# A change to a kernel

A Trainium2 kernel in Tile. Each change is traced through the code before it is run; then its result is given, and at the end why.

## The inputs

From the reference program:

~~~python
D_MODEL = 1024
BATCH = 1
SEQ = 128
DEPTH = 2
DEC_BATCH = 1
DEC_SEQ = 256
PAST_LEN = 128
GRID_W = 64
N_MIXERS = 2
N_REC = (DEPTH + 1) // 2
N_ATT = DEPTH // 2
HEAD_DIM = 128
N_HEADS = D_MODEL // HEAD_DIM
N_KV_HEADS = 2
GROUP = N_HEADS // N_KV_HEADS
QKV_DIM = (N_HEADS + 2 * N_KV_HEADS) * HEAD_DIM
ROPE_THETA = 10000.0
Q_BLOCK = 128
D_RNN = D_MODEL
LRU_BLOCKS = 16
LRU_BLOCK_W = D_RNN // LRU_BLOCKS
CONV_W = 4
LRU_C = 8.0
D_FF = 2816
N_SUB = 3
EPS = 1e-6
kernel_name = "hybrid_rglru_gqa_prefix_diffusion_step"
F32 = jnp.float32
_drawn_inputs = setup_inputs
def setup_inputs(seed: int = 0) -> dict:
    key = jax.random.key(seed)
    ks = jax.random.split(key, 26)
    def nrm(k, shape, s):
        return jax.random.normal(k, shape, F32) * s
    u = jax.random.uniform(ks[15], (N_REC, 2, D_RNN), F32, minval=0.9, maxval=0.999)
    a0 = u ** (1.0 / LRU_C)
    lam = jnp.log(a0) - jnp.log1p(-a0)
    return {
        "x_prompt": nrm(ks[0], (BATCH, SEQ, D_MODEL), 1.0),
        "x_sample": nrm(ks[1], (DEC_BATCH, DEC_SEQ, D_MODEL), 1.0),
        "c": nrm(ks[2], (DEC_BATCH, D_MODEL), 1.0),
        "state_lru": nrm(ks[3], (DEC_BATCH, N_REC, 2, D_RNN), 0.5),
        "cache_k": nrm(ks[4], (DEC_BATCH, N_ATT, PAST_LEN, N_KV_HEADS, HEAD_DIM), 1.0),
        "cache_v": nrm(ks[5], (DEC_BATCH, N_ATT, PAST_LEN, N_KV_HEADS, HEAD_DIM), 1.0),
        "c_ctx": nrm(ks[6], (D_MODEL,), 1.0),
        "mod_w": nrm(ks[7], (DEPTH, D_MODEL, N_SUB * 3 * D_MODEL), 0.5 * D_MODEL ** -0.5),
        "mod_b": nrm(ks[8], (DEPTH, N_SUB * 3 * D_MODEL), 0.02),
        "norm_g": 1.0 + nrm(ks[9], (DEPTH, N_SUB, D_MODEL), 0.02),
        "ffn_w_gu": nrm(ks[10], (DEPTH, 2, D_MODEL, 2 * D_FF), D_MODEL ** -0.5),
        "ffn_w_down": nrm(ks[11], (DEPTH, 2, D_FF, D_MODEL), D_FF ** -0.5),
        "lru_w_in": nrm(ks[12], (N_REC, D_MODEL, 2 * D_RNN), D_MODEL ** -0.5),
        "lru_conv_w": nrm(ks[13], (N_REC, CONV_W, D_RNN), CONV_W ** -0.5),
        "lru_conv_b": nrm(ks[14], (N_REC, D_RNN), 0.01),
        "lru_gate_w": nrm(ks[16], (N_REC, 2, 2, LRU_BLOCKS, LRU_BLOCK_W, LRU_BLOCK_W), LRU_BLOCK_W ** -0.5),
        "lru_gate_b": nrm(ks[17], (N_REC, 2, 2, D_RNN), 0.01),
        "lru_lambda": lam,
        "lru_w_out": nrm(ks[18], (N_REC, D_RNN, D_MODEL), D_RNN ** -0.5),
        "att_w_qkv": nrm(ks[19], (N_ATT, D_MODEL, QKV_DIM), D_MODEL ** -0.5),
        "att_q_g": 1.0 + nrm(ks[20], (N_ATT, HEAD_DIM), 0.02),
        "att_k_g": 1.0 + nrm(ks[21], (N_ATT, HEAD_DIM), 0.02),
        "att_w_o": nrm(ks[22], (N_ATT, N_HEADS * HEAD_DIM, D_MODEL), (N_HEADS * HEAD_DIM) ** -0.5),
        "final_g": 1.0 + nrm(ks[23], (D_MODEL,), 0.02),
    }
def setup_inputs(seed=0):
    import zlib
    import numpy as np
    out = dict(_drawn_inputs(seed))
    spreads = {}
    factors = {'cache_k': 4.985,
     'cache_v': 3.96,
     'lru_gate_b': 8.0,
     'att_q_g': 8.0,
     'att_k_g': 8.032,
     'final_g': 8.371}
    for name, (base, spread) in spreads.items():
        noise = np.random.default_rng([zlib.crc32(name.encode()), seed]).standard_normal(out[name].shape)
        drawn = base * np.exp(spread * noise) if base else spread * noise
        out[name] = __import__('jax').numpy.asarray(drawn.astype(out[name].dtype))
    for name, factor in factors.items():
        out[name] = (out[name] * factor).astype(out[name].dtype)
    return out
~~~

## The kernel

This version passes the check below. Parts that the changes do not touch are left out, as marked.

~~~python
from contextlib import ExitStack, contextmanager
import concourse.bass as bass
import concourse.tile as tile
from concourse import mybir
from concourse.masks import make_identity
from concourse._compat import with_exitstack
F32 = mybir.dt.float32
F32R = mybir.dt.float32r
I32 = mybir.dt.int32
AF = mybir.ActivationFunctionType
ALU = mybir.AluOpType
AX = mybir.AxisListType
PSUM = bass.MemoryType.PSUM
P = 128
D = 1024
KD = D // P
NP = 128
NS = 256
N = NP + NS
DFF = 2816
KF = DFF // P
HD = 128
NH = 8
NKV = 2
EPS = 1e-6
GP = slice(0, NP)
GS = slice(NP, N)
GRP = (GP, GS)
NB = N + 2
ALL = slice(0, N)
AUG = slice(0, NB)
NTM = 72
LH = 6
LKO = 4
HG = "babababa"
DH = False
XD = True
YD = True
GD = True
# ... lines 40 to 45 stand in the diff
for _n, _c in (("mod_b", 144), ("norm_g", 48), ("conv_w", 32), ("conv_b", 8), ("gate_b", 32), ("lam", 16),
               ("state", 16), ("final_g", 8), ("cvec", 16), ("q_g", 1), ("k_g", 1)):
    SM[_n] = (_o, _c)
    _o += _c
SMC = _o
class Net:
    def __init__(self, ctx, tc, a):
        self.tc, self.nc, self.a = tc, tc.nc, a
        nc = self.nc
        E = ctx.enter_context
        self.res = E(tc.tile_pool(name="res", bufs=1))
        self.wp = E(tc.tile_pool(name="wp", bufs=1))
        self.tp = E(tc.tile_pool(name="tp", bufs=1))
        self.sp = E(tc.tile_pool(name="sp", bufs=4))
        self.mm = E(tc.tile_pool(name="mm", bufs=7, space=PSUM))
        self.mi = E(tc.tile_pool(name="mi", bufs=1, space=PSUM))
        r = self.res
        self.X = r.tile([P, KD, N], F32, name="X")
        self.hh = r.tile([P, KD, NB], F32R, name="hh")
        self.hl = r.tile([P, KD, NB], F32R, name="hl")
        self.ident = r.tile([P, P], F32, name="ident")
        self.ones = r.tile([P, P], F32, name="ones")
        self.small = r.tile([P, SMC], F32, name="small")
# ... lines 69 to 73 left out
                    self.mod[l, s, t] = r.tile([P, KD, 2], F32, name=f"m{l}{s}{t}")
        self.fillq = []
        self.last = {}
    def sm(self, name, lo=0, n=None):
        o, c = SM[name]
        return self.small[:, o + lo:o + lo + (c if n is None else n)]
    @contextmanager
    def phase(self):
# ... lines 82 to 92 stand in the diff
    def bank(self):
        return self.mm.tile([P, 512], F32, tag="b", name="b")
    def misc(self):
        return self.mi.tile([P, 512], F32, tag="m", name="m")
    def weights(self, src, cols, dve=False):
        nc = self.nc
        raw = self.wp.tile([P, 1024], F32, tag="raw", name="raw", bufs=3)
        nc.sync.dma_start(raw[:, :cols], src)
        hi = self.wp.tile([P, 1024], F32R, tag="hi", name="hi", bufs=7)
        lo = self.wp.tile([P, 1024], F32R, tag="lo", name="lo", bufs=7)
        if dve:
            nc.vector.tensor_copy(hi[:, :cols], raw[:, :cols])
        else:
            nc.scalar.activation(hi[:, :cols], raw[:, :cols], AF.Copy)
        nc.vector.tensor_tensor(out=lo[:, :cols], in0=raw[:, :cols], in1=hi[:, :cols].bitcast(F32), op=ALU.subtract)
        return hi, lo
    def split(self, hi, lo, src, dve=False):
        if dve:
            self.nc.vector.tensor_copy(hi, src)
        else:
            self.nc.scalar.activation(hi, src, AF.Copy)
        return self.nc.vector.tensor_tensor(out=lo, in0=src, in1=hi.bitcast(F32), op=ALU.subtract)
    def mm3(self, out, lh, ll, rh, rl, start, stop):
        mm = self.nc.tensor.matmul
        first = mm(out, lhsT=lh, rhs=rh, start=start, stop=False)
        mm(out, lhsT=lh, rhs=rl, start=False, stop=False)
        mm(out, lhsT=ll, rhs=rh, start=False, stop=stop)
        return first
    def mmk(self, out, w, wk, k, cols, start, stop, xh=None, xl=None):
        xh = self.hh if xh is None else xh
        xl = self.hl if xl is None else xl
        c = slice(wk * P, wk * P + P)
        return self.mm3(out, w[0][:, c], w[1][:, c], xh[:, k, cols], xl[:, k, cols], start, stop)
    def mod_pe(self, l, n):
        nc = self.nc
        raw = self.wp.tile([P, 1024], F32, tag="raw", name="raw", bufs=3)
        nc.sync.dma_start(raw, self.a["mod_w"][l, n])
        ps = self.misc()
        for k in range(KD):
# ... lines 132 to 150 stand in the diff
        if prev is not None:
            self.tc.add_manual_dep(ins.ins, prev.ins.name,
                                   mybir.DependencyInfo(mybir.DependencyClass.NoSync, mybir.DependencyReason.DATA),
                                   reason="order")
        self.last[key] = ins
        return ins
    def col2(self, ap, n=KD):
        return ap.rearrange("p (k o) -> p k o", o=1).to_broadcast([P, n, 2])
    def mod_end(self, l, s, t, ks=slice(0, KD)):
        nc = self.nc
        m = self.mod[l, s, t][:, ks, :]
        n = ks.stop - ks.start
        b = self.col2(self.sm("mod_b", l * NTM + (s * 3 + t) * KD + ks.start, n), n)
        if t == 1:
            nc.vector.scalar_tensor_tensor(out=m, in0=m, scalar=1.0, in1=b, op0=ALU.add, op1=ALU.add)
            g = self.col2(self.sm("norm_g", (l * 3 + s) * KD + ks.start, n), n)
            nc.vector.tensor_tensor(out=m, in0=m, in1=g, op=ALU.mult)
        else:
            nc.vector.tensor_tensor(out=m, in0=m, in1=b, op=ALU.add)
            if t == 2 and s != 1:
                nc.vector.tensor_scalar(out=m, in0=m, scalar1=0.5, scalar2=None, op0=ALU.mult)
    def fill(self, n):
# ... lines 173 to 183 stand in the diff
        for _ in range(3):
            nc.vector.scalar_tensor_tensor(out=t, in0=y, scalar=-0.5, in1=y, op0=ALU.mult, op1=ALU.mult)
            nc.vector.tensor_tensor(out=t, in0=t, in1=v, op=ALU.mult)
            nc.vector.scalar_tensor_tensor(out=y, in0=t, scalar=1.5, in1=y, op0=ALU.add, op1=ALU.mult)
        return y
    def diag(self, col):
        d = self.sp.tile([P, P], F32, tag="dg", name="dg", bufs=3)
        self.nc.vector.tensor_scalar(out=d, in0=self.ident, scalar1=col, scalar2=None, op0=ALU.mult)
        return d
    def spread(self, out, y, n, key=None):
        for i in range(n):
            d = self.diag(y[:, i:i + 1])
            m = self.nc.tensor.matmul(out[:, i * P:(i + 1) * P], lhsT=self.ones, rhs=d, start=True, stop=True)
            if key:
                self.chain(key, m)
    def square(self, m):
        nc = self.nc
        if m == 0:
            self.acc = self.tp.tile([P, N], F32, tag="acc", name="acc", bufs=2)
        q = self.acc if m == 0 else self.t()
        nc.scalar.activation(q, self.X[:, m, :], AF.Square)
        if m == KD - 1:
            self.sq = q
        elif m:
            nc.vector.tensor_tensor(out=self.acc, in0=self.acc, in1=q, op=ALU.add)
# ... lines 209 to 211 left out
    def stats(self):
        nc = self.nc
        ps = self.misc()
        st = ps[:, N:]
# ... lines 216 to 220 left out
    def norm_end(self):
        self.spread(self.nps, self.ny, 3, "pe")
        self.R = self.tp.tile([P, N], F32, tag="R", name="R", bufs=2)
        self.nc.scalar.activation(self.R, self.nps[:, :N], AF.Copy)
    def pre(self, l, s, k):
        nc = self.nc
        for g in range(2):
            x, G = self.X[:, k, GRP[g]], self.mod[l, s, 1][:, k, g:g + 1]
            hi = self.hh[:, k, GRP[g]]
            nc.scalar.activation(hi, x, AF.Copy, scale=G)
            nc.vector.scalar_tensor_tensor(out=self.hl[:, k, GRP[g]], in0=x, scalar=G, in1=hi.bitcast(F32),
                                           op0=ALU.mult, op1=ALU.subtract)
    def shift_cols(self, l, s, ks=slice(0, KD)):
        self.split(self.hh[:, ks, N:NB], self.hl[:, ks, N:NB], self.mod[l, s, 0][:, ks, :])
    def hgen(self, l, s, k):
        nc = self.nc
        t = self.t()
        G, B = self.mod[l, s, 1], self.mod[l, s, 0]
        if HG[k] == "b":
# ... lines 240 to 242 left out
            for g in range(2):
                b, hi = B[:, k, g:g + 1], self.hh[:, k, GRP[g]]
# ... lines 245 to 252 left out
    def done(self, nxt, m):
        self.square(m)
        if nxt is None:
            if m == KD - 1:
                self.final()
            return
        if m == 0:
            self.shift_cols(*nxt)
        self.pre(*nxt, m)
    def update(self, l, s, m, b):
        for g in range(2):
            x = self.X[:, m, GRP[g]]
            self.nc.vector.scalar_tensor_tensor(out=x, in0=b[:, GRP[g]], scalar=self.mod[l, s, 2][:, m, g:g + 1], in1=x,
                                                op0=ALU.mult, op1=ALU.add)
    def bias(self, b):
        c = self.sp.tile([P, 2], F32, tag="bc", name="bc", bufs=8)
        self.nc.vector.tensor_copy(c, b[:, N:NB])
        return c
    def head(self, l, s, tiles, evac, ko=KD - 2, at=(6, 13)):
        banks = [self.bank() for _ in tiles]
        n = len(tiles)
        order = [(k, i) for k in range(ko) for i in range(n)]
        order += [(k, i) for i in range(n) for k in range(ko, KD)]
        self.last["pe"] = None
        for j, (k, i) in enumerate(order):
            if j == at[0]:
                self.stats()
            if j == at[1]:
                self.norm_end()
            first = self.mmk(banks[i][:, AUG], tiles[i], k, k, AUG, k == 0, k == KD - 1)
            if j <= at[1]:
                self.chain("pe", first)
        for k in range(ko):
            self.hgen(l, s, k)
        for i in range(n):
            evac(i, banks)
        for k in range(ko, KD):
            self.hgen(l, s, k)
    def plain(self, w):
        b = self.bank()
# ... lines 293 to 305 stand in the diff
            x = self.t()
            nc.scalar.activation(x, bg[:, ALL], AF.Silu)
            nc.vector.tensor_tensor(out=x, in0=x, in1=bu[:, ALL], op=ALU.mult)
            finish(j, x)
        def ev(i, banks):
            if i % 2 == 0:
                return
            bg, bu = banks[i - 1], banks[i]
            x, u = self.t(), self.t()
            cg, cu = self.bias(bg), self.bias(bu)
            nc.vector.tensor_tensor(out=x, in0=bg[:, ALL], in1=self.R, op=ALU.mult)
            nc.vector.tensor_tensor(out=u, in0=bu[:, ALL], in1=self.R, op=ALU.mult)
            for g in range(2):
                nc.scalar.activation(x[:, GRP[g]], x[:, GRP[g]], AF.Silu, bias=cg[:, g:g + 1])
# ... lines 320 to 328 stand in the diff
            evac(j, *b2)
            self.fill(fills[0] * (j + 1 - hp) // (KF - hp) - fills[0] * (j - hp) // (KF - hp))
        for m in range(KD):
            ws = [self.weights(dn[l, f, m, :, c:min(c + 1024, DFF)], min(1024, DFF - c)) for c in range(0, DFF, 1024)]
            b = self.bank()
            for k in range(KF):
                c = slice((k % 8) * P, (k % 8) * P + P)
                w = ws[k // 8]
                self.mm3(b[:, ALL], w[0][:, c], w[1][:, c], hid[:, k, :], hid[:, KF + k, :], k == 0, k == KF - 1)
            self.update(l, s, m, b)
            self.done(nxt, m)
            if m < 2:
                self.fill(fills[1] * (m + 1) // 2 - fills[1] * m // 2)
    def out_proj(self, l, src, xh, xl, nxt, B=KD - 2, ko=4):
        tiles = [self.weights(src[m], D) for m in range(B)]
        banks = [self.bank() for _ in range(B)]
        for k in range(ko):
            for w, b in zip(tiles, banks):
                self.mmk(b[:, ALL], w, k, k, ALL, k == 0, False, xh, xl)
        for m, (w, b) in enumerate(zip(tiles, banks)):
            for k in range(ko, KD):
                self.mmk(b[:, ALL], w, k, k, ALL, False, k == KD - 1, xh, xl)
            self.update(l, 1, m, b)
            self.done(nxt, m)
        for m in range(B, KD):
            w = self.weights(src[m], D)
            b = self.bank()
            for k in range(KD):
                self.mmk(b[:, ALL], w, k, k, ALL, k == 0, k == KD - 1, xh, xl)
            self.update(l, 1, m, b)
            self.done(nxt, m)
    def lru_prep(self):
        nc = self.nc
        sp = self.res
        n = 16
        lam = self.sm("lam")
        z = sp.tile([P, n], F32, name="lz")
        q = sp.tile([P, n], F32, name="lq")
        u = sp.tile([P, n], F32, name="lu")
        self.cl = sp.tile([P, n], F32, name="lc")
        self.ncl = sp.tile([P, n], F32, name="lnc")
        V = nc.vector
        V.tensor_scalar(out=z, in0=lam, scalar1=-1.0, scalar2=None, op0=ALU.mult)
        V.tensor_tensor(out=q, in0=z, in1=lam, op=ALU.min)
        V.tensor_scalar(out=u, in0=z, scalar1=0.0, scalar2=None, op0=ALU.max)
        nc.scalar.activation(z, q, AF.Exp)
        V.tensor_scalar(out=q, in0=z, scalar1=2.0, scalar2=None, op0=ALU.add)
        V.reciprocal(out=q, in_=q)
        V.tensor_tensor(out=z, in0=z, in1=q, op=ALU.mult)
        V.tensor_tensor(out=q, in0=z, in1=z, op=ALU.mult)
        c = self.cl
        V.tensor_scalar(out=c, in0=q, scalar1=1.0 / 17, scalar2=1.0 / 15, op0=ALU.mult, op1=ALU.add)
        for i in (13, 11, 9, 7, 5, 3, 1):
            V.tensor_tensor(out=c, in0=c, in1=q, op=ALU.mult)
            V.tensor_scalar(out=c, in0=c, scalar1=1.0 / i, scalar2=None, op0=ALU.add)
        V.tensor_tensor(out=c, in0=c, in1=z, op=ALU.mult)
        V.scalar_tensor_tensor(out=c, in0=c, scalar=2.0, in1=u, op0=ALU.mult, op1=ALU.add)
        V.tensor_scalar(out=c, in0=c, scalar1=8.0, scalar2=None, op0=ALU.mult)
        V.tensor_scalar(out=self.ncl, in0=c, scalar1=-1.0, scalar2=None, op0=ALU.mult)
    def lru(self, nxt):
        nc = self.nc
        V, S = nc.vector, nc.scalar
        a = self.a
        T_ = self.ph.tile
# ... lines 393 to 412 left out
        def conv(k, b, raw=False):
# ... lines 414 to 428 left out
        def gates(k):
# ... lines 430 to 433 left out
            for d in range(2):
                for g in range(2):
                    c = slice(((k % 2) * 4 + d * 2 + g) * P, ((k % 2) * 4 + d * 2 + g + 1) * P)
                    ps = self.bank()
# ... lines 438 to 443 left out
        def decay(k):
            for d in range(2):
                L(tt(k, d), rr(k, d), AF.Tanh, scale=self.cl[:, d * KD + k:d * KD + k + 1])
                L(rr(k, d), rr(k, d), AF.Exp, scale=self.ncl[:, d * KD + k:d * KD + k + 1])
            for d in range(2):
                q = self.t(LP)
                S.activation(q, rr(k, d), AF.Square)
                V.scalar_tensor_tensor(out=tt(k, d), in0=q, scalar=1.0, in1=tt(k, d), op0=ALU.add, op1=ALU.mult)
        def drive(k):
            L(pair(ttt, k, 3), pair(ttt, k, 3), AF.Sqrt)
            V.tensor_tensor(out=pair(ixt, k, 4), in0=pair(ixt, k, 4), in1=pair(ttt, k, 3), op=ALU.mult)
        def scan(k):
            h = []
            for d in range(2):
                o = tt(k, d)[:, :N]
                for g in range(2):
                    src = slice(0, NP) if g == 0 else slice(130, LP)
                    A_, U_, O_ = rr(k, d)[:, src], ix(k, d)[:, src], o[:, GRP[g]]
                    if d:
                        A_, U_, O_ = A_[:, ::-1], U_[:, ::-1], O_[:, ::-1]
                    V.tensor_tensor_scan(out=O_, data0=A_, data1=U_,
                                         initial=self.sm("state", d * KD + k, 1) if g else 0.0,
                                         op0=ALU.mult, op1=ALU.add)
                h.append(o)
                col = NP - 1 if d == 0 else 0
                V.tensor_copy(self.nst[:, d * KD + k:d * KD + k + 1], o[:, col:col + 1])
            V.tensor_tensor(out=xct[:, k, :N], in0=h[0], in1=h[1], op=ALU.add)
        def outy(k):
            y = xct[:, k, :N]
            V.tensor_tensor(out=y, in0=y, in1=gy(k), op=ALU.mult)
# ... lines 474 to 479 stand in the diff
        def xb(k):
            conv(k, self.plain(self.weights(w_in[k], D, DH)))
        def yb(k):
            b = self.plain(self.weights(w_in[KD + k], D, DH))
            if GD:
                V.tensor_copy(gy(k), b[:, :N])
            else:
                S.activation(gy(k), b[:, :N], AF.Copy)
# ... lines 488 to 491 left out
        ops = {"M": mods, "x": xb, "y": yb, "g": gates, "G": gelu, "E": decay, "Q": drive, "S": scan, "O": outy}
        for tok in PROG.split():
            for k in tok[1:]:
                ops[tok[0]](int(k))
        nc.sync.dma_start(a["new_state"], self.nst)
        self.out_proj(0, a["lru_w_out"], yh, yl, nxt)
    def attn(self, nxt):
# ... lines 499 to 508 stand in the diff
        oh, ol = take(KD * N), take(KD * N)
        oh = oh.rearrange("p (k n) -> p k n", n=N)
        ol = ol.rearrange("p (k n) -> p k n", n=N)
# ... lines 512 to 517 stand in the diff
        nc.sync.dma_start(cs, a["rope"])
        nc.sync.dma_start(perm, a["perm"])
        nc.sync.dma_start(ck, a["cache"])
# ... lines 521 to 636 stand in the diff
        for k in range(KD):
            y = self.t()
# ... lines 639 to 685 stand in the diff
def kernel(**inputs):
    import numpy as np
    import concourse.bacc as bacc
    from concourse.bass_utils import run_bass_kernel_spmd
    def arr(n):
        return np.asarray(inputs[n])
    def cols(x):
        return x.reshape(-1, P).T
    def wtiles(w):
        k, n = w.shape[-2:]
        w = w.reshape(w.shape[:-2] + (k // P, P, n // P, P))
        nd = w.ndim
        w = w.transpose(tuple(range(nd - 4)) + (nd - 2, nd - 3, nd - 4, nd - 1))
        return np.ascontiguousarray(w.reshape(w.shape[:-2] + (k,)))
    h = {}
    x = np.concatenate([arr("x_prompt")[0], arr("x_sample")[0]], axis=0)
    h["x"] = np.ascontiguousarray(x.T.reshape(KD, P, N).transpose(1, 0, 2))
    cv = np.stack([arr("c_ctx"), arr("c")[0]], axis=0)
    h["cv"] = np.ascontiguousarray(cv)
    parts = {
# ... lines 706 to 708 left out
        "cvec": cv.reshape(2, KD, P).transpose(2, 1, 0).reshape(P, 2 * KD),
        "q_g": cols(arr("att_q_g")), "k_g": cols(arr("att_k_g")),
    }
    h["small"] = np.ascontiguousarray(np.concatenate([parts[n] for n in SM], axis=1))
    mw = arr("mod_w")
    mod = np.ascontiguousarray(mw.transpose(0, 2, 1).reshape(2, NTM, P, D))
    mod[0, :KD] = wtiles(mw[0, :, :D])
    mod[0, 7 * KD:8 * KD] = wtiles(mw[0, :, 7 * D:8 * D])
    h["mod_w"] = mod
    h["gu"] = wtiles(arr("ffn_w_gu"))
# ... lines 719 to 727 left out
    wq = arr("att_w_qkv")[0]
    h["w_qkv"] = wtiles(wq[:, :10 * P])
    h["w_v"] = np.ascontiguousarray(wq[:, 10 * P:].reshape(2, 4, P, 2 * P).transpose(0, 2, 1, 3).reshape(2, P, D))
    h["w_o"] = wtiles(arr("att_w_o")[0])
# ... lines 732 to 736 left out
    inv = (np.float32(10000.0) ** (-np.arange(nf, dtype=np.float32) / np.float32(nf))).astype(np.float32)
    rope = np.zeros((P, 2, NS), np.float32)
# ... lines 739 to 746 left out
    perm = np.zeros((P, P), np.float32)
# ... lines 748 to 755 left out
    for n, shape in (("y", (KD, P, N)), ("new_state", (P, 16)), ("new_k", (NKV, P, NP)), ("new_v", (NP, 2 * P))):
# ... lines 757 to 763 left out
    st = np.ascontiguousarray(r["out_new_state"].T).reshape(1, 1, 2, D)
# ... lines 765 to 767 left out
~~~

## The check

Each version is built for the chip and then run in the instruction-level simulator with its race detector on. The run must end, and the outputs must be finite and agree with the reference within bounds. A version can fail by a data race, a semaphore race, a deadlock, NaN or inf, wrong values, a read of memory that it has not written, or a refusal by the build. The simulator fills memory that was never written with NaN and refuses most reads of bytes that still belong to an earlier tile. Tile gives a tile its slot at its first write; tiles of one tag take their slots in the order in which the code first writes them, while other ready work may be reordered; a deadlock over slots is found when the kernel is built.

## Change 1, to the kernel above

~~~diff
--- before.py
+++ after.py
@@ -40,6 +40,10 @@
 PROG = "g0 x6 g1 x7 g2 g3 E012 y0 Q012 y1 S012 M01 g4 y2 g5 M2 y3 E345 M3 y4 Q345 M4 y5 S345 M5 g6 y6 M6 g7 M7 G012345 y7 E67 Q67 S67 O012345 G67 O67"
 RSQRT_MAGIC = 1597463007.0
 SLOT = 392
+AH = 6
+PIN = True
+ADG = True
+APROG = "v006 Tab v106 U01 v206 T23 v068 v168 v268 p4 ja ka c0 jb c1 kb s0 c2 p5 s1 T45 t0 c3 s2 t1 m0 p6 c4 s3 t2 m1 c5 s4 t3 m2 p7 c6 s5 t4 m3 T67 c7 s6 t5 m4 w005 s7 t6 m5 w106 t7 m6 m7 w206 w058 w168 w268 w308 w408 w508 w608 w708"
 LP = 386
 SM = {}
 _o = 0
@@ -82,11 +86,15 @@
         with self.tc.tile_pool(name="ph", bufs=1) as p:
             self.ph = p
             yield
-    def fill_setup(self):
-        nc = self.nc
-        self.sb = self.ph.tile([P, 2, D], F32, name="sb")
-        nc.sync.dma_start(self.sb, self.a["cv"].rearrange("(o v) d -> o v d", o=1).to_broadcast([P, 2, D]))
-        nc.scalar.activation(self.sb, self.sb, AF.Silu)
+    @contextmanager
+    def filling(self):
+        nc = self.nc
+        with self.tc.tile_pool(name="fp", bufs=1) as p:
+            self.fp = p
+            self.sb = p.tile([P, 2, D], F32, name="sb")
+            nc.sync.dma_start(self.sb, self.a["cv"].rearrange("(o v) d -> o v d", o=1).to_broadcast([P, 2, D]))
+            nc.scalar.activation(self.sb, self.sb, AF.Silu)
+            yield
     def t(self, w=N, dt=F32):
         t = self.tp.tile([P, SLOT], dt, tag="t", name="t", bufs=9)
         return t[:, :w]
@@ -132,19 +140,22 @@
             nc.tensor.matmul(ps[:, :2], lhsT=raw[:, k * P:(k + 1) * P], rhs=self.sT[:, k, :], start=k == 0, stop=k == KD - 1)
         st, k = divmod(n, KD)
         nc.vector.tensor_copy(self.mod[l, st // 3, st % 3][:, k, :], ps[:, :2])
-    def mod_col(self, l, n, end=True):
-        nc = self.nc
-        raw = self.ph.tile([P, 1024], F32, tag="mraw", name="mraw", bufs=2)
-        nc.sync.dma_start(raw, self.a["mod_w"][l, n])
+    def mod_dot(self, l, n, raw):
+        nc = self.nc
         st, k = divmod(n, KD)
         m = self.mod[l, st // 3, st % 3]
         for v in range(2):
-            junk = self.ph.tile([P, 1024], F32, tag="junk", name="junk", bufs=1)
+            junk = self.fp.tile([P, 1024], F32, tag="junk", name="junk", bufs=1)
             i = nc.vector.tensor_tensor_reduce(
                 out=junk, in0=raw, in1=self.sb[:, v, :], scale=1.0, scalar=0.0,
                 op0=ALU.mult, op1=ALU.add, accum_out=m[:, k, v:v + 1])
             self.chain("fill", i)
-        if end and k == KD - 1:
+    def mod_col(self, l, n):
+        raw = self.fp.tile([P, 1024], F32, tag="mraw", name="mraw", bufs=2)
+        self.nc.sync.dma_start(raw, self.a["mod_w"][l, n])
+        self.mod_dot(l, n, raw)
+        st, k = divmod(n, KD)
+        if k == KD - 1:
             self.mod_end(l, st // 3, st % 3)
     def chain(self, key, ins):
         prev = self.last.get(key)
@@ -173,11 +184,9 @@
         for _ in range(n):
             if self.fillq:
                 self.mod_col(*self.fillq.pop(0))
-    def rstd(self, ps, n, inv):
-        nc = self.nc
-        v = self.sp.tile([P, 8], F32, tag="rv", name="rv")[:, :n]
-        y = self.sp.tile([P, 8], F32, tag="ry", name="ry")[:, :n]
-        t = self.sp.tile([P, 8], F32, tag="rt", name="rt")[:, :n]
+    def rstd(self, ps, n, inv, pool=None):
+        nc = self.nc
+        v, y, t = [(pool or self.sp).tile([P, 24 if pool else 4], F32, tag=x, name=x, bufs=3)[:, :n] for x in ("rv", "ry", "rt")]
         nc.vector.tensor_scalar(out=v, in0=ps, scalar1=inv, scalar2=EPS, op0=ALU.mult, op1=ALU.add)
         nc.vector.tensor_scalar(out=y.bitcast(I32), in0=v.bitcast(I32), scalar1=-0.5, scalar2=RSQRT_MAGIC,
                                 op0=ALU.mult, op1=ALU.add)
@@ -293,13 +302,11 @@
         for k in range(KD):
             self.mmk(b[:, ALL], w, k, k, ALL, k == 0, k == KD - 1)
         return b
-    def ffn(self, l, s, fills, nxt, hp=3):
+    def ffn(self, l, s, fills, nxt, tiles=None, hp=3):
         nc = self.nc
         f = s // 2
         gu, dn = self.a["gu"], self.a["down"]
         hid = self.ph.tile([P, 2 * KF, N], F32R, name="hid")
-        if fills[0]:
-            self.fill_setup()
         def finish(j, x):
             self.last["fill"] = self.split(hid[:, j, :], hid[:, KF + j, :], x)
         def evac(j, bg, bu):
@@ -320,9 +327,8 @@
                 nc.vector.scalar_tensor_tensor(out=x[:, GRP[g]], in0=u[:, GRP[g]], scalar=cu[:, g:g + 1], in1=x[:, GRP[g]],
                                                op0=ALU.add, op1=ALU.mult)
             finish(i // 2, x)
-        tiles = []
-        for j in range(hp):
-            tiles += [self.weights(gu[l, f, j], D), self.weights(gu[l, f, KF + j], D)]
+        if tiles is None:
+            tiles = [self.gu_tile(l, f, i) for i in range(2 * hp)]
         self.head(l, s, tiles, ev)
         for j in range(hp, KF):
             b2 = [self.plain(self.weights(gu[l, f, i], D)) for i in (j, KF + j)]
@@ -474,6 +480,7 @@
             self.split(yh[:, k, :], yl[:, k, :], y, YD)
         def gelu(k):
             L(gy(k), gy(k), AF.Gelu_apprx_tanh)
+        self.lru_prep()
         w_in = a["lru_w_in"]
         tiles = [self.weights(w_in[m], D) for m in range(LH)]
         self.head(0, 1, tiles, lambda i, banks: conv(i, banks[i], True), ko=LKO)
@@ -499,10 +506,17 @@
         nc = self.nc
         V, S, T = nc.vector, nc.scalar, nc.tensor
         a = self.a
+        G = NH // NKV
         cnt = [0]
         def take(w, dt=F32R):
             cnt[0] += 1
             return self.ph.tile([P, w], dt, name=f"at{cnt[0]}")
+        def mm(*args, **kw):
+            return self.chain("pe", T.matmul(*args, **kw)) if PIN else T.matmul(*args, **kw)
+        def mm3(out, lh, ll, rh, rl, start, stop):
+            mm(out, lhsT=lh, rhs=rh, start=start, stop=False)
+            mm(out, lhsT=lh, rhs=rl, start=False, stop=False)
+            mm(out, lhsT=ll, rhs=rh, start=False, stop=stop)
         KP = [(take(P), take(P)) for _ in range(NKV)]
         KA = [(take(N), take(N)) for _ in range(NKV)]
         VV = [(take(2 * P), take(2 * P)) for _ in range(4)]
@@ -512,6 +526,7 @@
         Q = [(take(N), take(N)) for _ in range(3)]
         PTP = [(take(P), take(P)) for _ in range(2)]
         PTS = [(take(3 * NS), take(3 * NS)) for _ in range(2)]
+        xs = [take(N, F32) for _ in range(8)]
         cs = take(2 * NS, F32).rearrange("p (a b) -> p a b", b=NS)
         perm = take(P, F32)
         ck = take(4 * P, F32).rearrange("p (a b) -> p a b", b=P)
@@ -521,116 +536,166 @@
         for kv in range(NKV):
             self.split(KA[kv][0][:, :P], KA[kv][1][:, :P], ck[:, kv, :])
         self.split(VV[0][0], VV[0][1], ck[:, 2:4, :].rearrange("p a b -> p (a b)"))
-        def rope(x, sw):
-            T.matmul(sw, lhsT=perm, rhs=x, start=True, stop=True)
+        ids = {"a": 0, "b": 1, **{str(h): 2 + h for h in range(NH)}}
+        sq, rs, qs, nqs, kr, ss, ww, st = {}, {}, {}, {}, {}, {}, {}, []
+        gg = lambda i: self.sm("k_g" if i < 2 else "q_g")
+        xt = lambda i: xs[i % 8]
+        def raw(i, b):
+            x = xt(i)
+            sq[i] = self.bias(b)
+            V.tensor_tensor(out=x, in0=b[:, ALL], in1=self.R, op=ALU.mult)
+        def raw2(i):
+            x, q, c = xt(i), self.t(), sq[i]
+            cg = self.ph.tile([P, 2], F32, tag="cg", name="cg", bufs=4)
+            V.tensor_scalar(out=cg, in0=c, scalar1=gg(i), scalar2=None, op0=ALU.mult)
+            for g in range(2):
+                S.activation(q[:, GRP[g]], x[:, GRP[g]], AF.Square, bias=c[:, g:g + 1])
+            for g in range(2):
+                S.activation(x[:, GRP[g]], x[:, GRP[g]], AF.Identity, scale=gg(i), bias=cg[:, g:g + 1])
+            sq[i] = q
+        def qkv(i):
+            w = self.weights(a["w_qkv"][(i + 8) % 10], D)
+            b = self.bank()
+            for k in range(KD):
+                c = slice(k * P, k * P + P)
+                mm3(b[:, ALL], w[0][:, c], w[1][:, c], self.hh[:, k, ALL], self.hl[:, k, ALL], k == 0, k == KD - 1)
+            q = self.t()
+            S.activation(q, b[:, ALL], AF.Square)
+            S.activation(xt(i), b[:, ALL], AF.Copy, scale=gg(i))
+            sq[i] = q
+        def stat(tiles):
+            if not st:
+                st.append(self.misc())
+            for i in tiles:
+                q, j = sq.pop(i), len(st) - 1
+                for c in range(3):
+                    mm(st[0][:, 3 * j + c:3 * j + c + 1], lhsT=q[:, c * P:(c + 1) * P], rhs=self.ones[:, 0:1], start=True, stop=True)
+                st.append(i)
+        def rst():
+            m, tiles = st[0], st[1:]
+            st.clear()
+            n = 3 * len(tiles)
+            y = self.rstd(m[:, :n], n, 1.0 / HD, self.ph)
+            sc = self.ph.tile([P, 24], F32, tag="sc", name="sc", bufs=3)
+            ns = self.ph.tile([P, 24], F32, tag="ns", name="ns", bufs=3)
+            V.tensor_scalar(out=sc[:, :n], in0=y, scalar1=HD ** -0.5, scalar2=None, op0=ALU.mult)
+            V.tensor_scalar(out=ns[:, :n], in0=y, scalar1=-HD ** -0.5, scalar2=None, op0=ALU.mult)
+            for j, i in enumerate(tiles):
+                rs[i], qs[i], nqs[i] = [z[:, 3 * j:3 * j + 3] for z in (y, sc, ns)]
+        def rope(x):
+            sw = self.misc()[:, :NS]
+            mm(sw, lhsT=perm, rhs=x, start=True, stop=True)
             t2 = self.t(NS)
             V.tensor_tensor(out=t2, in0=sw, in1=cs[:, 1, :], op=ALU.mult)
             V.tensor_tensor(out=x, in0=x, in1=cs[:, 0, :], op=ALU.mult)
             V.tensor_tensor(out=x, in0=x, in1=t2, op=ALU.add)
-        def load(b, gname, raw):
-            x, sq = self.t(), self.t()
-            if raw:
-                c = self.bias(b)
-                V.tensor_tensor(out=x, in0=b[:, ALL], in1=self.R, op=ALU.mult)
-                for g in range(2):
-                    S.activation(sq[:, GRP[g]], x[:, GRP[g]], AF.Square, bias=c[:, g:g + 1])
-                    V.tensor_scalar(out=x[:, GRP[g]], in0=x[:, GRP[g]], scalar1=c[:, g:g + 1], scalar2=self.sm(gname),
-                                    op0=ALU.add, op1=ALU.mult)
-            else:
-                S.activation(sq, b[:, ALL], AF.Square)
-                V.tensor_scalar(out=x, in0=b[:, ALL], scalar1=self.sm(gname), scalar2=None, op0=ALU.mult)
-            m = self.misc()
-            st = m[:, NS:]
-            for i in range(3):
-                T.matmul(st[:, i:i + 1], lhsT=sq[:, i * P:(i + 1) * P], rhs=self.ones[:, 0:1], start=True, stop=True)
-            return x, self.rstd(st[:, :3], 3, 1.0 / HD), m[:, :NS]
-        def kprep(kv, b, raw):
-            x, y, sw = load(b, "k_g", raw)
-            R = self.bank()
-            self.spread(R, y, 3)
+        def kspread(kv):
+            kr[kv] = self.bank()
+            self.spread(kr[kv], rs[kv], 3, "pe" if PIN else None)
+        def kprep(kv):
+            x, R = xt(kv), kr[kv]
             V.tensor_tensor(out=x, in0=x, in1=R[:, :N], op=ALU.mult)
             nc.sync.dma_start(a["new_k"][kv], x[:, GP])
             self.split(KP[kv][0], KP[kv][1], x[:, GP])
-            rope(x[:, GS], sw)
+            rope(x[:, GS])
             self.split(KA[kv][0][:, P:], KA[kv][1][:, P:], x[:, GS])
-        def vprep(i, ps):
-            v = self.t(2 * P)
-            S.activation(v, ps, AF.Copy)
-            if i == 0:
-                nc.sync.dma_start(a["new_v"], v)
-            self.split(VV[i + 1][0], VV[i + 1][1], v)
-        def soft(ps, pt, w, qs, outh, outl):
-            mx = self.sp.tile([P, 1], F32, tag="mx", name="mx", bufs=6)
-            sm_ = self.sp.tile([P, 1], F32, tag="sm", name="sm", bufs=6)
-            V.tensor_reduce(out=mx, in_=ps, axis=AX.X, op=ALU.max)
-            V.tensor_scalar(out=mx, in0=mx, scalar1=qs, scalar2=-1.0, op0=ALU.mult, op1=ALU.mult)
-            e = self.t(w)
-            S.activation(e, ps, AF.Exp, scale=qs, bias=mx, accum_out=sm_)
-            V.reciprocal(out=sm_, in_=sm_)
-            d = self.diag(sm_)
-            for i in range(w // P):
-                T.matmul(pt[:, i * P:(i + 1) * P], lhsT=e[:, i * P:(i + 1) * P], rhs=d, start=True, stop=True)
-            self.split(outh, outl, pt.rearrange("p (i q) -> p i q", q=P))
-        def qprep(h, b, raw):
-            x, y, sw = load(b, "q_g", raw)
-            qs = self.sp.tile([P, 4], F32, tag="qs", name="qs")
-            V.tensor_scalar(out=qs[:, :3], in0=y, scalar1=HD ** -0.5, scalar2=None, op0=ALU.mult)
-            rope(x[:, GS], sw)
+        def qprep(h):
+            x = xt(2 + h)
+            rope(x[:, GS])
+            self.split(*Q[h % 3], x)
+        def score(h):
+            kv = h // G
             qh, ql = Q[h % 3]
-            self.split(qh, ql, x)
-            return qs
-        def score(h, qs):
-            kv = h // (NH // NKV)
-            qh, ql = Q[h % 3]
-            b = [self.bank() for _ in range(3)]
-            self.mm3(b[0][:, N:], qh[:, GP], ql[:, GP], KP[kv][0], KP[kv][1], True, True)
+            b = [self.bank() for _ in range(2)]
+            mm3(b[0][:, N:], qh[:, GP], ql[:, GP], KP[kv][0], KP[kv][1], True, True)
             for u in range(2):
                 c = slice((u + 1) * P, (u + 2) * P)
-                self.mm3(b[u + 1][:, :N], qh[:, c], ql[:, c], KA[kv][0], KA[kv][1], True, True)
+                mm3(b[u][:, :N], qh[:, c], ql[:, c], KA[kv][0], KA[kv][1], True, True)
+            src = [b[0][:, N:], b[0][:, :N], b[1][:, :N]]
+            mx = self.ph.tile([P, 3], F32, tag="mx", name="mx", bufs=4)
+            sm_ = self.ph.tile([P, 3], F32, tag="sm", name="sm", bufs=4)
+            for u in range(3):
+                V.tensor_reduce(out=mx[:, u:u + 1], in_=src[u], axis=AX.X, op=ALU.max)
+            V.tensor_tensor(out=mx, in0=mx, in1=nqs[2 + h], op=ALU.mult)
+            e = [self.t(P if u == 0 else N) for u in range(3)]
+            for u in range(3):
+                S.activation(e[u], src[u], AF.Exp, scale=qs[2 + h][:, u:u + 1], bias=mx[:, u:u + 1], accum_out=sm_[:, u:u + 1])
+            V.reciprocal(out=sm_, in_=sm_)
+            dg = []
+            for u in range(3):
+                d = self.ph.tile([P, P], F32, tag="ds", name="ds", bufs=6)
+                if ADG:
+                    S.activation(d, self.ident, AF.Copy, scale=sm_[:, u:u + 1])
+                else:
+                    V.tensor_scalar(out=d, in0=self.ident, scalar1=sm_[:, u:u + 1], scalar2=None, op0=ALU.mult)
+                dg.append(d)
+            ss[h] = (b, src, e, dg)
+        def trans(h):
+            b, src, e, dg = ss[h]
             pp = PTP[h % 2]
-            soft(b[0][:, N:], b[0][:, N:], P, qs[:, 0:1], *[x.rearrange("p (i q) -> p i q", q=P) for x in pp])
             ps = [x.rearrange("p (i q) -> p i q", q=NS) for x in PTS[h % 2]]
-            for u in range(2):
-                soft(b[u + 1][:, :N], b[u + 1][:, :N], N, qs[:, u + 1:u + 2], *[x[:, :, u * P:(u + 1) * P] for x in ps])
-            return b[0], pp, ps
-        def mixv(h, o, pp, ps):
-            kv = h // (NH // NKV)
+            out = [pp] + [[x[:, :, u * P:(u + 1) * P] for x in ps] for u in range(2)]
+            for u in range(3):
+                n = src[u].shape[-1] // P
+                for i in range(n):
+                    mm(src[u][:, i * P:(i + 1) * P], lhsT=e[u][:, i * P:(i + 1) * P], rhs=dg[u], start=True, stop=True)
+            for u in range(3):
+                self.split(*out[u], src[u] if u == 0 else src[u].rearrange("p (i q) -> p i q", q=P))
+            ss[h] = (b[1], pp, ps)
+        def mixv(h):
+            o, pp, ps = ss.pop(h)
+            kv = h // G
             d = slice(kv * P, (kv + 1) * P)
-            self.mm3(o[:, GP], VV[1][0][:, d], VV[1][1][:, d], pp[0], pp[1], True, True)
+            mm3(o[:, GP], VV[1][0][:, d], VV[1][1][:, d], pp[0], pp[1], True, True)
             for i, vi in enumerate((0, 2, 3)):
-                self.mm3(o[:, GS], VV[vi][0][:, d], VV[vi][1][:, d], ps[0][:, i, :], ps[1][:, i, :], i == 0, i == 2)
+                mm3(o[:, GS], VV[vi][0][:, d], VV[vi][1][:, d], ps[0][:, i, :], ps[1][:, i, :], i == 0, i == 2)
             self.split(oh[:, h, :], ol[:, h, :], o[:, :N])
-        wq = a["w_qkv"]
-        order = [8, 9, 0, 1]
-        tiles = [self.weights(wq[m], D) for m in order]
-        qs, st = {}, {}
-        def vtok(i):
-            ps = self.bank()[:, :2 * P]
+        def vpart(i, ks):
             c = slice(i * P, (i + 1) * P)
-            for k in range(KD):
+            for k in ks:
                 w = vw[k // 4]
                 kc = slice((k % 4) * 2 * P, (k % 4 + 1) * 2 * P)
-                self.mm3(ps, self.hh[:, k, c], self.hl[:, k, c], w[0][:, kc], w[1][:, kc], k == 0, k == KD - 1)
-            vprep(i, ps)
-        def ev(i, banks):
-            if i < 2:
-                kprep(i, banks[i], True)
+                mm3(vb[i][:, :2 * P], self.hh[:, k, c], self.hl[:, k, c], w[0][:, kc], w[1][:, kc], k == 0, k == KD - 1)
+            if ks[-1] == KD - 1:
+                ps = vb[i][:, :2 * P]
+                if i == 0:
+                    v = self.t(2 * P)
+                    S.activation(v, ps, AF.Copy)
+                    nc.sync.dma_start(a["new_v"], v)
+                    ps = v
+                self.split(VV[i + 1][0], VV[i + 1][1], ps)
+        def wout(m, ks):
+            if m not in ww:
+                ww[m] = (self.weights(a["w_o"][m], D), self.bank())
+            w, b = ww[m]
+            for k in ks:
+                c = slice(k * P, k * P + P)
+                mm3(b[:, ALL], w[0][:, c], w[1][:, c], oh[:, k, :], ol[:, k, :], k == 0, k == KD - 1)
+            if ks[-1] == KD - 1:
+                self.update(1, 1, m, b)
+                self.done(nxt, m)
+        tiles = [self.weights(a["w_qkv"][(i + 8) % 10], D) for i in range(AH)]
+        self.head(1, 1, tiles, lambda i, banks: raw(i, banks[i]))
+        vw = [self.weights(a["w_v"][i], D) for i in range(2)]
+        vb = [self.bank() for _ in range(3)]
+        S.activation(take(1, F32), self.R[:, 0:1], AF.Exp)
+        for i in range(AH):
+            raw2(i)
+        for tok in APROG.split():
+            c, r = tok[0], tok[1:]
+            if c == "v":
+                i, lo, hi = map(int, r)
+                vpart(i, range(lo, hi))
+            elif c in "TU":
+                stat([ids[x] for x in r])
+                if c == "T":
+                    rst()
+            elif c == "w":
+                m, lo, hi = map(int, r)
+                wout(m, range(lo, hi))
             else:
-                qs[i - 2] = qprep(i - 2, banks[i], True)
-        self.head(1, 1, tiles, ev)
-        vw = [self.weights(a["w_v"][i], D) for i in range(2)]
-        for i in range(3):
-            vtok(i)
-        for h in range(2, NH + 3):
-            if h >= 3:
-                mixv(h - 3, *st.pop(h - 3))
-            if h < NH:
-                b = self.plain(self.weights(wq[h], D))
-            if h - 2 < NH:
-                st[h - 2] = score(h - 2, qs.pop(h - 2))
-            if h < NH:
-                qs[h] = qprep(h, b, False)
-        self.out_proj(1, a["w_o"], oh, ol, nxt)
+                {"j": lambda: kspread(ids[r]), "k": lambda: kprep(ids[r]), "p": lambda: qkv(ids[r]), "c": lambda: qprep(int(r)), "s": lambda: score(int(r)),
+                 "t": lambda: trans(int(r)), "m": lambda: mixv(int(r))}[c]()
     def final(self):
         nc = self.nc
         self.norm()
@@ -639,47 +704,55 @@
             nc.vector.scalar_tensor_tensor(out=y, in0=self.X[:, k, :], scalar=self.sm("final_g", k, 1), in1=self.R,
                                            op0=ALU.mult, op1=ALU.mult)
             nc.sync.dma_start(self.a["y"][k], y)
-    def start(self):
+    def start(self, tiles):
         nc, a = self.nc, self.a
         T_ = self.ph.tile
         sh = T_([P, KD, D], F32, name="sh")
-        nc.sync.dma_start(self.small, a["small"])
+        sc = T_([P, KD, D], F32, name="sc")
         make_identity(nc, self.ident)
         nc.gpsimd.memset(self.ones, 1.0)
         nc.scalar.activation(self.sT.rearrange("p k v -> p (k v)"), self.sm("cvec"), AF.Silu)
-        self.fill_setup()
         ps = self.bank()[:, :2 * KD].rearrange("p (n v) -> p n v", v=2)
         for k in range(KD):
-            self.mod_col(0, KD + k, False)
+            nc.sync.dma_start(sc[:, k, :], a["mod_w"][0, KD + k])
+            nc.sync.dma_start(self.X[:, k, :], a["x"][:, k, :])
             nc.sync.dma_start(sh[:, k, :], a["mod_w"][0, k])
-            nc.sync.dma_start(self.X[:, k, :], a["x"][:, k, :])
+            self.mod_dot(0, KD + k, sc[:, k, :])
             for kk in range(KD):
                 nc.tensor.matmul(ps[:, k, :], lhsT=sh[:, k, kk * P:(kk + 1) * P], rhs=self.sT[:, kk, :],
                                  start=kk == 0, stop=kk == KD - 1)
             nc.vector.tensor_copy(self.mod[0, 0, 0][:, k, :], ps[:, k, :])
-            for t in range(2):
+            for t in (1, 0):
                 self.mod_end(0, 0, t, slice(k, k + 1))
+            self.pre(0, 0, k)
             self.shift_cols(0, 0, slice(k, k + 1))
             self.square(k)
-            self.pre(0, 0, k)
+            for _ in range(2):
+                if len(tiles) < 6:
+                    tiles.append(self.gu_tile(0, 0, len(tiles)))
+    def gu_tile(self, l, f, i):
+        return self.weights(self.a["gu"][l, f, i // 2 + KF * (i % 2)], D)
     def run(self):
         self.nst = self.res.tile([P, 16], F32, name="nst")
         self.fillq = [(0, n) for n in range(16, 72) if n // KD != 7] + [(1, n) for n in range(72)]
-        with self.phase():
-            self.start()
-        self.lru_prep()
-        with self.phase():
-            self.ffn(0, 0, (38, 2), (0, 1), 3)
+        self.nc.sync.dma_start(self.small, self.a["small"])
+        with self.filling():
+            tiles = []
+            with self.phase():
+                self.start(tiles)
+            with self.phase():
+                self.ffn(0, 0, (38, 2), (0, 1), tiles)
         with self.phase():
             self.lru((0, 2))
-        with self.phase():
-            self.ffn(0, 2, (32, 0), (1, 0))
-        with self.phase():
-            self.ffn(1, 0, (40, 0), (1, 1))
+        with self.filling():
+            with self.phase():
+                self.ffn(0, 2, (40, 0), (1, 0))
+            with self.phase():
+                self.ffn(1, 0, (40, 0), (1, 1))
         with self.phase():
             self.attn((1, 2))
         with self.phase():
-            self.ffn(1, 2, (8, 0), None)
+            self.ffn(1, 2, (0, 0), None)
 @with_exitstack
 def tile_step(ctx: ExitStack, tc: tile.TileContext, a):
     Net(ctx, tc, a).run()
~~~

### Trace

1. Hunks in order.
- Constants `AH = 6`, `PIN`, `ADG`, `APROG`.
- `filling()`: new pool `fp` for `sb`, `junk`, `mraw`.
- `mod_dot` split out of `mod_col`.
- `rstd`: tags rv/ry/rt, `bufs=3`, width 24 in `ph` or 4 in `sp`.
- `ffn`: optional `tiles`, no `fill_setup`.
- `lru`: calls `lru_prep` first.
- `attn`: chained `mm`, `xs` (8 tiles), program driven by `APROG`; touches tags b (7), m (1), t (9), hi/lo (7), bc, cg, ds, mx, sm, sc, ns.
- `start`: tile `sc`, six early `gu_tile` loads.
- `run`: `small` DMA moved, fill counts changed.

2. Fill queue. Layer 0 has 56 − 8 = 48 entries, layer 1 has 72, total 120. New pops: 38+2, 40, 40 = 120. Old: 40+32+40+8 = 120. Are the mods written before use? After ffn(0,0): layer 0 n=16..55 and, skipping 56..63, 16 + ... the list is 16..55 (40 entries), then 64..71. So 40 pops end at n=55, as before. ffn(0,2) pops 64..71 and layer 1 n=0..31 during the gate loop, before `update` (needs 64..71) and `done((1,0))` (needs 0..15). ffn(1,0) pops 32..71 before its down loop; `done((1,1))` needs 24..39. ffn(1,2) pops nothing, so no closed `fp` is touched. `lru` runs outside `filling`; its `mods` body is left out.

3. `start`. Per k: `sc[:,k]` DMA, then `mod_dot` writes `mod[0,0,1][:,k]`; PE writes `ps[:, k, :]` and `nc.vector.tensor_copy` copies it to `mod[0,0,0]`; `mod_end` t=1,0; then `pre`, `shift_cols`. Writes precede reads. `small` is loaded in `run` first. Six tiles hold 6 of 7 hi/lo slots until `head`; nothing in `start` asks for another hi. Space in bytes: X 12288, hh+hl 24704, ident/ones 1024, small 1288, mods about 1.2K, wp 69632, tp 14112+3072, sp about 2K, so about 129.3K; fp 8192+4096+8192 = 20480; sh+sc 65536. Correcting the sum: 12288+24704+1024+1288+1152+69632+17184+2000 = 129272; plus 86016 = 215288. ffn needs 129272+20480+67584 = 217336 with the same buffers the passing version held, so `start` is smaller than a total that already fits. The ceiling therefore exceeds the 208 KiB estimate or tp is smaller; either way `start` fits.

4. `attn` space. KP 2048, KA 6144, VV 8192, oh/ol 24576, Q 9216, PTP 2048, PTS 12288, xs 12288, cs/perm/ck 4608, ds 3072, small tags about 2K: about 86.5K, below ffn's 88064 (fp closed). The margin is 1.5K. Small tags padded to 32 B: cg 128, sc/ns 576, rv/ry/rt 864, mx/sm 256, take(1) 32 = 1856. Total 84480+1856 = 86336 < 88064. It fits.

5. PSUM tag b through the head. Six banks B1..B6, released by `raw`. `raw` needs `R` from `norm_end` (misc bank) and bc slots (6 of 8, read by `raw2`). `vb` allocates at first write: v0,v1,v2. v0 takes slot 7; v1, v2 wait for `raw(0)`, `raw(1)` on DVE, which depend only on head matmuls earlier on PE. `head` emits `hgen(0..5)` before `raw`, and `hgen(6,7)` after; `v006` needs hh k<6 only. `vw` needs two hi slots: one free, one after tile 0's last matmul. No cycle.

6. Tag t at `raw2`. Six q tiles live: q0,q1 consumed at Tab, q2,q3 at U01, q4,q5 at T23. `hgen` temporaries are short lived. 6 of 9 slots, with `v068` taking one later. Room remains.

7. Misc bank (1 slot). Tab: columns 0..5, freed by `rstd`'s first read. U01 opens a new tile, j=0,1; T23 continues with j=2,3 (len(st)−1: after two appends len 3, j=2), columns 0..11, n=12 ≤ 24. No `rope` lies between U01 and T23. Each stat matmul has `start=True, stop=True` and a single column; the Trainium skill, PSUM — Partial Sum Buffer, states that a first matmul clears bits only, not data, so earlier columns survive. Later: T45 between s1 and t0, T67 between m3 and c7; ropes alternate, each freed by its `t2` multiply.

8. sc/ns/ry slots (3 each). Four `rst` calls: R1(a,b), R2(0..3), R3(4,5), R4(6,7). R4 needs a free slot: ry of R1 is read by `ja`, `jb`, early; sc, ns of R1 have no readers and free at once. R4 at T67 precedes s6; R3 precedes s4. Every `qs`/`nqs` key exists when read.

9. `xs[i % 8]`. Ids 6,7 use xs6, xs7; id 8 (p6) reuses xs0, id 9 (p7) xs1. `ka`, `kb` come far before p6, p7, and Tile orders the overwrite after the `new_k` DMA. p4 before T45 and c4; p5 before T45; p6 before c6; p7 before T67. Weight index `(i+8)%10`: id 0→8, id 2→0, id 9→7, matching the old order.

10. Q[h%3]. c3 overwrites Q0 after s0; c4 after s1; c5 after s2 (…s2 t1 m0 p6 c4 s3 t2 m1 c5); c6 after s3; c7 after s4. c_h precedes s_h everywhere. PTP/PTS[h%2]: t2 overwrites slot 0 after m0; t3 after m1 ("t2 m1 c5 s4 t3"); likewise up to t7 after m5. Order holds.

11. Bank count in the pipeline. `score` takes two banks; b0 is freed after t_h, b1 after m_h. At s2: s0.b1, s1 (2), s2 (2) = 5. At p6: s1.b1, s2 (2), p6 = 4; s3 brings at most 6. At w005: after s6 t5 m4, live s5.b1, s6 (2), w0 = 4; s7: 6; t6, m5: s6.b1, s7 (2), w0 = 4; w106: 5; t7 m6 m7: w0, w1; w206: 3. Never above 7. hi slots: at most three `w_o` tiles held plus prefetch; later tiles wait on earlier ones.

12. Long w groups. w005 reads oh[0..4], m4 done; w106 reads 0..5 after m5; w058 reads 5..7 after m7. Each group has its own bank, so no foreign `start` clears it. The three `vb` groups likewise.

13. Shared bank b0. Prompt scores at columns 384..511, sample block 0 at 0..383, both groups sequential and complete. `trans` overwrites src after the exps read it. `mixv` writes b1[:, GP] then GS groups after the split read b1; the GP group finishes before GS starts. Tile serialises engines within the tile.

14. Tag t in scores. Three e per score, live until t_h. At s1: e0 (3), q of p5 and p4 (2, until T45), e1 (3) = 8; s1 holds 8 of 9, with c2's t2 freed earlier. T45 frees two; t0 frees three. At s5: e4, q8 (p6), q9 (p7), e5 = 8; q8 lives through s3, s4 at 7. c6's t2 comes with e4+2 = 5 live. At t4 three go. Peak 8. If slots were a strict ring, q8 would block; allocation is from a free pool. ds (6): d of s_h and s_{h+1} = 6 exactly; s_{h+2} follows t_h. It closes with no spare.

15. PE chain. Chained matmuls follow program order, which is consistent with all slot waits above; `out_proj`-style `done` is unchained.

16. Numerics. `mx * nqs` gives −max·scale, exp uses `scale=qs`; column u matches token blocks 0,1,2. `raw2`: Square(x+c), then Identity(g·x + c·g). `Copy` with pointer `scale` and no bias is used on PSUM in `qkv` and on SBUF for `d`; ScalarE reads both. The dummy Exp reads `R`, finite. `rstd` width 4 in `sp` must cover the n in `stats`, left out; `spread(..., 3)` shows three columns.

17. No fault was found. The riskiest places are the slot budgets: ds at exactly 6 and t at 8 of 9, closed by `t0` following `T45` and by each `t` preceding the score two heads on. The forecast is a pass, with a build deadlock the main residual risk.

Verdict before the run: it passes the check (chance of passing: 70 in 100).

### Result

The version passed the check.

## Why change 1 passed

A near version read memory that it had not written, or went out of bounds:

~~~text
RuntimeError: Attempt to read data for sbuf tensor at17_9663 (id: 1371) accessed memory that's potentially conflicting with
  - hid_7056 (line 309, id: 976)
~~~

From that version to this one:

~~~diff
--- before.py
+++ after.py
@@ -44,5 +44,5 @@
 PIN = True
 ADG = True
-APROG = "v006 Tab v106 U01 v206 T23 v068 v168 v268 p4 ja ka c0 jb c1 kb s0 c2 p5 s1 T45 t0 c3 s2 t1 m0 p6 c4 s3 t2 m1 c5 s4 t3 m2 p7 c6 s5 t4 m3 T67 c7 s6 t5 m4 w006 s7 t6 m5 w106 t7 m6 m7 w206 w068 w168 w268 w308 w408 w508 w608 w708"
+APROG = "v006 Tab v106 U01 v206 T23 v068 v168 v268 p4 ja ka c0 jb c1 kb s0 c2 p5 s1 T45 t0 c3 s2 t1 m0 p6 c4 s3 t2 m1 c5 s4 t3 m2 p7 c6 s5 t4 m3 T67 c7 s6 t5 m4 w005 s7 t6 m5 w106 t7 m6 m7 w206 w058 w168 w268 w308 w408 w508 w608 w708"
 LP = 386
 SM = {}
~~~

The weakest place is the early start of `wout` while heads are still being mixed. `mixv(h)` is the only writer of a head's block: `self.split(oh[:, h, :], ol[:, h, :], o[:, :N])`. `wout` reads `oh[:, k, :]` and `ol[:, k, :]` for `k` in `range(lo, hi)`.

The rule comes from the code. Tile orders accesses as the code issues them, so a read issued before its write does not wait for that write. A token `w<m><lo><hi>` is safe only after `m<hi-1>`.

Here `w005` follows `m4` and reads k = 0..4. `w106` follows `m5` and reads 0..5. `w206`, `w058` and the rest follow `m7`.

The near version had `w006` directly after `m4`. It read k = 5 three tokens before `m5` writes it (`s7 t6 m5`). Counting `take` calls, KP is at1 to at4, KA at5 to at8, VV at9 to at16, so `at17` is `oh`. The message names no block, but the only block of `oh` that the near string reads ahead of its write is `oh[:, 5, :]`, whose bytes still belonged to an ffn phase's `hid`. Changing to `w005` and `w058` moves k = 5 behind `m7`.

On a chip the near version would likely add stale data into bank m = 0 (not run). The simulator pass settles nothing about the chip.

The trace in hindsight. The forecast was right. Step 12 decided it: "w005 reads oh[0..4], m4 done".

Step 3 is false in "tp 14112+3072": `acc` and `R` each take 2 × 1536, so tp is 20256, and the base 129272 becomes 132344. Its "or tp is smaller" was a guess in the wrong direction. The comparison of 86016 with 88064 is unaffected.

Step 17 ranked the `ds` and `t` slot budgets as riskiest; the near run broke at the `oh` read instead.

Step 2 (`mods`), steps 5 and 6 (`hgen`) and step 16 (`stats`) rested on left-out lines. The result settles these for the checker, along with space and the slot deadlock.

To carry over. When a token string interleaves an accumulation over blocks with the steps that produce those blocks, expand each `range(lo, hi)` and confirm that the writer of block `hi-1` stands earlier in the string.
